# RMS-norm statistics for selected (group, norm) pairs: broadcast column sums on TensorE, row-wise root on ScalarE, sliced reciprocal on VectorE, with the planner and semaphores to match

A Trainium2 kernel in raw Bass, reviewed for correctness before it was run.

## The reference

~~~python
import jax, jax.numpy as jnp
from jax import lax
import numpy as np
D_MODEL = 1024
BATCH = 1
SEQ = 128
DEPTH = 2
DEC_BATCH = 1
DEC_SEQ = 1024
PAST_LEN = 128
GRID_W = 64
MIXER_ORDER = ('rglru', 'pool')
N_MIXERS = len(MIXER_ORDER)
D_RNN = D_MODEL
N_LRU_BLOCKS = 4
LRU_BLOCK = D_RNN // N_LRU_BLOCKS
CONV_W = 4
CONV_LEFT = 2
LRU_C = 8.0
POOL_WINDOWS = (2, 4, 8, 16)
N_POOL_GROUPS = len(POOL_WINDOWS)
POOL_GROUP = D_MODEL // N_POOL_GROUPS
D_FF = -(-8 * D_MODEL // (3 * 256)) * 256
N_MOD = 6
EPS = 1e-6
POS_THETA = 10000.0
kernel_name = 'hybrid_rglru_pool_diffusion_step'
def rms_norm(x, g):
    x32 = x.astype(jnp.float32)
    y = x32 * lax.rsqrt(jnp.mean(x32 * x32, axis=-1, keepdims=True) + EPS)
    return (y * g.astype(jnp.float32)).astype(x.dtype)
def modulation(cond, w, b):
    m = jax.nn.silu(cond) @ w + b
    return jnp.split(m[:, None, :], N_MOD, axis=-1)
def grid_pos_emb(t_len, dtype):
    rows = t_len // GRID_W
    r = jnp.repeat(jnp.arange(rows), GRID_W)
    col = jnp.tile(jnp.arange(GRID_W), rows)
    quarter = D_MODEL // 4
    omega = 1.0 / (POS_THETA ** (jnp.arange(quarter, dtype=jnp.float32) / quarter))
    def emb(p):
        ang = p.astype(jnp.float32)[:, None] * omega[None, :]
        return jnp.concatenate([jnp.sin(ang), jnp.cos(ang)], axis=-1)
    return jnp.concatenate([emb(r), emb(col)], axis=-1).astype(dtype)
def centred_depthwise_conv(u, w, b):
    t_len = u.shape[1]
    up = jnp.pad(u, ((0, 0), (CONV_LEFT, CONV_W - 1 - CONV_LEFT), (0, 0)))
    y = up[:, 0:t_len] * w[0]
    for k in range(1, CONV_W):
        y = y + up[:, k:k + t_len] * w[k]
    return y + b
def _lin_combine(left, right):
    a1, b1 = left
    a2, b2 = right
    return a1 * a2, a2 * b1 + b2
def rglru_direction(u, wa, ba, wx, bx, lam, h0, reverse):
    bsz, t_len, _ = u.shape
    u32 = u.astype(jnp.float32)
    ub = u32.reshape(bsz, t_len, N_LRU_BLOCKS, LRU_BLOCK)
    ra = jnp.einsum('btnd,nde->btne', ub, wa.astype(jnp.float32)).reshape(bsz, t_len, D_RNN)
    ix = jnp.einsum('btnd,nde->btne', ub, wx.astype(jnp.float32)).reshape(bsz, t_len, D_RNN)
    r = jax.nn.sigmoid(ra + ba.astype(jnp.float32))
    i = jax.nn.sigmoid(ix + bx.astype(jnp.float32))
    log_a = -LRU_C * r * jax.nn.softplus(-lam.astype(jnp.float32))
    a = jnp.exp(log_a)
    b = jnp.sqrt(-jnp.expm1(2.0 * log_a)) * (i * u32)
    a_cum, b_cum = lax.associative_scan(_lin_combine, (a, b), reverse=reverse, axis=1)
    h = a_cum * h0.astype(jnp.float32)[:, None, :] + b_cum
    h_last = h[:, 0] if reverse else h[:, -1]
    return h, h_last
def rglru_mixer(h, h0, w_in, conv_w, conv_b, wa, ba, wx, bx, lam, w_out):
    z = h @ w_in
    gate_br, rec = jnp.split(z, 2, axis=-1)
    u = centred_depthwise_conv(rec, conv_w, conv_b)
    hf, sf = rglru_direction(u, wa[0], ba[0], wx[0], bx[0], lam[0], h0[:, 0], False)
    hb, sb = rglru_direction(u, wa[1], ba[1], wx[1], bx[1], lam[1], h0[:, 1], True)
    mixed = (hf + hb) * jax.nn.gelu(gate_br.astype(jnp.float32))
    y = mixed.astype(h.dtype) @ w_out
    return y, jnp.stack([sf, sb], axis=1).astype(h.dtype)
def centred_window_mean(u32, win):
    t_len = u32.shape[1]
    cs = jnp.pad(jnp.cumsum(u32, axis=1), ((0, 0), (1, 0), (0, 0)))
    t = jnp.arange(t_len)
    lo = jnp.clip(t - win // 2, 0, t_len)
    hi = jnp.clip(t + win // 2, 0, t_len)
    cnt = (hi - lo).astype(jnp.float32)
    return (cs[:, hi] - cs[:, lo]) / cnt[None, :, None]
def pool_mixer(h, pool_w, pool_b, pool_scale):
    bsz, t_len, _ = h.shape
    groups = h.astype(jnp.float32).reshape(bsz, t_len, N_POOL_GROUPS, POOL_GROUP)
    pooled = jnp.stack(
        [centred_window_mean(groups[:, :, gi], win) - groups[:, :, gi]
         for gi, win in enumerate(POOL_WINDOWS)], axis=2)
    y = jnp.einsum('btgc,gcd->btgd', pooled, pool_w.astype(jnp.float32)).reshape(bsz, t_len, D_MODEL)
    y = (y + pool_b.astype(jnp.float32)) * pool_scale.astype(jnp.float32)
    return y.astype(h.dtype)
def swiglu(h, w_in, w_out):
    gate, up = jnp.split(h @ w_in, 2, axis=-1)
    return (jax.nn.silu(gate) * up) @ w_out
def layer_forward(x, cond, p, h0):
    sh1, sc1, g1, sh2, sc2, g2 = modulation(cond, p['mod_w'], p['mod_b'])
    h = rms_norm(x, p['mix_pre_g']) * (1.0 + sc1) + sh1
    state = None
    if p['kind'] == 'rglru':
        y, state = rglru_mixer(h, h0, p['w_in'], p['conv_w'], p['conv_b'], p['gate_a_w'], p['gate_a_b'],
                               p['gate_x_w'], p['gate_x_b'], p['lam'], p['w_out'])
    else:
        y = pool_mixer(h, p['pool_w'], p['pool_b'], p['pool_scale'])
    x = x + g1 * rms_norm(y, p['mix_post_g'])
    h = rms_norm(x, p['ffn_pre_g']) * (1.0 + sc2) + sh2
    x = x + g2 * rms_norm(swiglu(h, p['ffn_w_in'], p['ffn_w_out']), p['ffn_post_g'])
    return x, state
def setup_inputs(seed: int = 0) -> dict:
    key = jax.random.key(seed)
    ks = iter(jax.random.split(key, 48))
    d = D_MODEL
    def nrm(shape, scale):
        return jax.random.normal(next(ks), shape, jnp.float32) * scale
    def gain(shape):
        return 1.0 + nrm(shape, 0.05)
    def lru_lambda():
        u = jax.random.uniform(next(ks), (2, D_RNN), jnp.float32, 0.9, 0.999)
        a0 = u ** (1.0 / LRU_C)
        return jnp.log(a0) - jnp.log1p(-a0)
    inp = {}
    inp['x_prompt'] = nrm((BATCH, SEQ, d), 1.0)
    inp['x_sample'] = nrm((DEC_BATCH, DEC_SEQ, d), 1.0)
    inp['state_l0_rglru'] = nrm((DEC_BATCH, 2, D_RNN), 0.5)
    inp['c'] = nrm((DEC_BATCH, d), 1.0)
    inp['c_ctx'] = nrm((d,), 1.0)
    inp['l0_mod_w'] = nrm((d, N_MOD * d), 0.5 * d ** -0.5)
    inp['l0_mod_b'] = nrm((N_MOD * d,), 0.01)
    inp['l0_mix_pre_g'] = gain((d,))
    inp['l0_mix_post_g'] = gain((d,))
    inp['l0_w_in'] = nrm((d, 2 * D_RNN), d ** -0.5)
    inp['l0_conv_w'] = nrm((CONV_W, D_RNN), CONV_W ** -0.5)
    inp['l0_conv_b'] = nrm((D_RNN,), 0.01)
    inp['l0_gate_a_w'] = nrm((2, N_LRU_BLOCKS, LRU_BLOCK, LRU_BLOCK), LRU_BLOCK ** -0.5)
    inp['l0_gate_a_b'] = nrm((2, D_RNN), 0.01)
    inp['l0_gate_x_w'] = nrm((2, N_LRU_BLOCKS, LRU_BLOCK, LRU_BLOCK), LRU_BLOCK ** -0.5)
    inp['l0_gate_x_b'] = nrm((2, D_RNN), 0.01)
    inp['l0_lambda'] = lru_lambda()
    inp['l0_w_out'] = nrm((D_RNN, d), D_RNN ** -0.5)
    inp['l0_ffn_pre_g'] = gain((d,))
    inp['l0_ffn_post_g'] = gain((d,))
    inp['l0_ffn_w_in'] = nrm((d, 2 * D_FF), d ** -0.5)
    inp['l0_ffn_w_out'] = nrm((D_FF, d), D_FF ** -0.5)
    inp['l1_mod_w'] = nrm((d, N_MOD * d), 0.5 * d ** -0.5)
    inp['l1_mod_b'] = nrm((N_MOD * d,), 0.01)
    inp['l1_mix_pre_g'] = gain((d,))
    inp['l1_mix_post_g'] = gain((d,))
    inp['l1_pool_w'] = nrm((N_POOL_GROUPS, POOL_GROUP, POOL_GROUP), POOL_GROUP ** -0.5)
    inp['l1_pool_b'] = nrm((d,), 0.01)
    inp['l1_pool_scale'] = gain((d,))
    inp['l1_ffn_pre_g'] = gain((d,))
    inp['l1_ffn_post_g'] = gain((d,))
    inp['l1_ffn_w_in'] = nrm((d, 2 * D_FF), d ** -0.5)
    inp['l1_ffn_w_out'] = nrm((D_FF, d), D_FF ** -0.5)
    return inp
def reference(x_prompt, x_sample, state_l0_rglru, c, c_ctx,
              l0_mod_w, l0_mod_b, l0_mix_pre_g, l0_mix_post_g, l0_w_in, l0_conv_w, l0_conv_b,
              l0_gate_a_w, l0_gate_a_b, l0_gate_x_w, l0_gate_x_b, l0_lambda, l0_w_out,
              l0_ffn_pre_g, l0_ffn_post_g, l0_ffn_w_in, l0_ffn_w_out,
              l1_mod_w, l1_mod_b, l1_mix_pre_g, l1_mix_post_g, l1_pool_w, l1_pool_b, l1_pool_scale,
              l1_ffn_pre_g, l1_ffn_post_g, l1_ffn_w_in, l1_ffn_w_out):
    layers = [
        dict(kind=MIXER_ORDER[0 % N_MIXERS], mod_w=l0_mod_w, mod_b=l0_mod_b,
             mix_pre_g=l0_mix_pre_g, mix_post_g=l0_mix_post_g, w_in=l0_w_in,
             conv_w=l0_conv_w, conv_b=l0_conv_b, gate_a_w=l0_gate_a_w, gate_a_b=l0_gate_a_b,
             gate_x_w=l0_gate_x_w, gate_x_b=l0_gate_x_b, lam=l0_lambda, w_out=l0_w_out,
             ffn_pre_g=l0_ffn_pre_g, ffn_post_g=l0_ffn_post_g,
             ffn_w_in=l0_ffn_w_in, ffn_w_out=l0_ffn_w_out),
        dict(kind=MIXER_ORDER[1 % N_MIXERS], mod_w=l1_mod_w, mod_b=l1_mod_b,
             mix_pre_g=l1_mix_pre_g, mix_post_g=l1_mix_post_g, pool_w=l1_pool_w,
             pool_b=l1_pool_b, pool_scale=l1_pool_scale,
             ffn_pre_g=l1_ffn_pre_g, ffn_post_g=l1_ffn_post_g,
             ffn_w_in=l1_ffn_w_in, ffn_w_out=l1_ffn_w_out),
    ]
    cached_states = {0: state_l0_rglru}
    y_prompt = x_prompt
    ctx_cond = c_ctx[None, :]
    new_states = {}
    for i in range(DEPTH):
        p = layers[i]
        h0 = jnp.zeros((y_prompt.shape[0], 2, D_RNN), y_prompt.dtype) if p['kind'] == 'rglru' else None
        y_prompt, st = layer_forward(y_prompt, ctx_cond, p, h0)
        if st is not None:
            new_states[i] = st
    y_sample = x_sample + grid_pos_emb(x_sample.shape[1], x_sample.dtype)[None]
    for i in range(DEPTH):
        p = layers[i]
        h0 = cached_states[i] if p['kind'] == 'rglru' else None
        y_sample, _ = layer_forward(y_sample, c, p, h0)
    return (y_prompt, y_sample, new_states[0])
_drawn_inputs = setup_inputs
def setup_inputs(seed=0):
    import zlib
    import numpy as np
    out = dict(_drawn_inputs(seed))
    spreads = {}
    factors = {'state_l0_rglru': 8.0,
     'l0_mix_post_g': 4.17,
     'l0_gate_a_b': 36.849,
     'l0_gate_x_b': 8.0,
     'l0_ffn_pre_g': 3.031,
     'l0_ffn_post_g': 3.997,
     'l1_mod_b': 4.097,
     'l1_mix_pre_g': 4.377,
     'l1_mix_post_g': 4.257,
     'l1_pool_b': 35.158,
     'l1_pool_scale': 3.825,
     'l1_ffn_pre_g': 3.297,
     'l1_ffn_post_g': 4.248}
    for name, (base, spread) in spreads.items():
        noise = np.random.default_rng([zlib.crc32(name.encode()), seed]).standard_normal(out[name].shape)
        drawn = base * np.exp(spread * noise) if base else spread * noise
        out[name] = __import__('jax').numpy.asarray(drawn.astype(out[name].dtype))
    for name, factor in factors.items():
        out[name] = (out[name] * factor).astype(out[name].dtype)
    return out
~~~

## The kernel before

This version passed the check below.

Parts that the change does not touch are left out, as marked.

~~~python
from contextlib import ExitStack
import numpy as np
import concourse.bass as bass
from concourse import mybir
F32 = mybir.dt.float32
F32R = mybir.dt.float32r
ALU = mybir.AluOpType
ACT = mybir.ActivationFunctionType
P = 128
D = 1024
KT = D // P
CTX = 128
LAT = 1024
T = CTX + LAT
NG = 3
GT = T // NG
DFF = 2816
HB = 2
NB = DFF // (HB * P)
NLB = 4
GRID_W = 64
GRID_H = LAT // GRID_W
WINDOWS = (2, 4, 8, 16)
EPS = 1e-6
GC = 2048
PAD = 8
GU = GT + PAD
UNEVEN = ((0, GU), (GU, 2 * GT + PAD), (2 * GT + PAD, T))
EVEN = tuple((g * GT, (g + 1) * GT) for g in range(NG))
SRC = 3 * PAD + GT
CP, LP = 2, CTX + 5
RL = T + 8
CTX_C, LAT_C = 1, 0
V_C, V_CCTX, V_CONVW, V_CONVB, V_BA, V_BX, V_LAM, V_STATE, V_POOLB = 0, 8, 16, 48, 56, 72, 88, 104, 120
V_GAIN, V_PSCALE = 128, 192
V_MODB = 200
NV = 296
G_MIXPRE, G_MIXPOST, G_FFNPRE, G_FFNPOST = 0, 8, 16, 24
C_ID, C_EDGE = 0, P
EDGES = [(w, w // 2, w // 2 - 1) for w in WINDOWS]
NC = C_EDGE + sum(a + b for _, a, b in EDGES)
NPOS = 4 * GRID_H + 4 * GRID_W
FIRST_MODS = 8
FIRST_SUM = 16
STAGED = 6
X_AHEAD = 6
MOD_TURNS = [2, 6, 3, 7, 0, 4, 1, 5]
FIRST_PARTS = MOD_TURNS[0::2]
STAGE_SLOT = [1, 2, 0, 3, 4, 5]
ROW_BANKS = [(7, 2 * P)] + [(i % 2, 0) for i in range(FIRST_MODS - 1)]
TURN_BANKS = (7, 2, 3, 7)
TURN, TURN_BACK = 6, 7
TAIL = 2
# ... lines 54 to 64 left out
STEPS = [[(0, (0, 1)), (0, (2,))] + together(range(1, NB - TURN)) + snake(list(range(NB - TURN, NB))),
         snake(list(range(TURN_BACK))) + together(range(TURN_BACK, NB - TAIL)) + snake(list(range(NB - TAIL, NB)))]
SNAKE = NB - TURN + 1
LATER_MODS = [(0, 22), (0, 23)] + [(1, m) for m in range(24)]
STEP_MODS = {(0, 1): [(0, 20), (0, 21)]}
# ... lines 70 to 72 left out
POOL_AFTER = {(0, SNAKE + 11): 0, (1, 1): 1, (1, 6): 2}
FINAL = [[max(s for s, (b, groups) in enumerate(steps) if g in groups) for g in range(NG)] for steps in STEPS]
WOUT_LOADS = (0, 1, 2, 3, 0, 1)
WOUT_TURNS = ((0, 1, 2, 3), (1, 2, 3, 4), (2, 3, 4, 5))
# ... lines 77 to 99 left out
MIX_PHASES = [("rec", 0), ("rec", 1), ("gates", 0), ("rec", 2), ("gates", 1), ("rec", 3), ("gates", 2),
              ("branch", 0), ("gates", 3), ("branch", 1), ("branch", 2), ("branch", 3)]
MODS_BEHIND = {("rec", 2): (8, 9), ("gates", 1): (9, 10), ("rec", 3): (10, 11), ("gates", 2): (11, 12),
               ("branch", 0): (12, 13), ("gates", 3): (13, 14), ("branch", 1): (14, 15), ("branch", 2): (15, 16),
               ("branch", 3): (16, 17)}
STREAM = stream_order()
Q = {item: q for q, item in enumerate(STREAM)}
WEIGHT = {item: w for w, item in enumerate(i for i in STREAM if i[0] != "mod")}
MOD = {item: STAGED + m for m, item in enumerate(i for i in STREAM if i[0] == "mod")}
# ... lines 109 to 115 left out
LANDED = landed_values()
FILLS = {(0, 0): [("rec", 2, 0, 0), ("rec", 2, 0, 1)],
# ... lines 118 to 133 left out
UNITS = mixer_units()
UNIT = {u: p for p, u in enumerate(UNITS)}
UNIT_END = {}
for _u, _p in UNIT.items():
    UNIT_END[_u[:2]] = _p + 1
P_TOTAL = len(UNITS)
# ... lines 140 to 146 left out
P_BANK, P_FREE = unit_banks()
UNITS_ON = [max(p + 1 for p in range(P_TOTAL) if P_BANK[p] == b) for b in range(8)]
O_XIN = 0
O_WOUT = O_XIN + 2 * T // P
# ... lines 151 to 170 left out
PAIR, OUT, PRODUCTS = product_order()
BESIDE = (4, 5, 0, 1, 4, 5, 4, 5)
LAST_BESIDE = (4, 5, 0, 1, 2, 3, 4, 5)
POOL_BANKS = (4, 5, 2, 3, 4, 5, 2, 3)
# ... lines 175 to 188 left out
OUT_BANK = out_banks()
# ... lines 190 to 203 left out
OUT_FREE, OUT_AFTER_PAIR, PAIR_FREE = free_counts()
POOL_OUTS = [OUT["pool", g, m] for g in range(NG) for m in range(KT)]
W_OUTS = range(O_WOUT, O_FFN0)
FRESH = [OUT[1, s, g, m] for s, (b, groups) in enumerate(STEPS[1]) for g in groups
         if all(g not in before for _, before in STEPS[1][:s]) for m in range(KT)]
ADDED = {n: i + 1 for i, n in enumerate(n for n in range(len(OUT_BANK)) if n not in POOL_OUTS and n not in W_OUTS
# ... lines 210 to 216 left out
def cols(layer, s, g):
    return UNEVEN[g] if layer == 0 and s >= SNAKE else EVEN[g]
def norm_cols(g, n):
    return UNEVEN[g] if n in UNEVEN_NORMS else EVEN[g]
def norm_tiles(width):
# ... lines 222 to 243 left out
AT = product_times()
AT_PRODUCT = {"gate": 3 * KT * (GT + 32) / 2400, "out": 3 * HB * (GT + 32) / 2400}
AT_WOUT = [AT["out", n] - AT_PRODUCT["gate"] for n in W_OUTS]
def merged(times, chains):
# ... lines 248 to 250 left out
    def upto(t):
        while heads:
# ... lines 253 to 256 left out
            if next(chain, "end") == "end":
                assert not left, (left, chain)
                del heads[n]
    return upto
# ... lines 261 to 263 left out
ENDLESS = 1e9
FIRST_END = 200.0
LAST_BEGIN = AT["gate", PAIR[1, len(STEPS[1]) - 2, 1, 0]] - AT_PRODUCT["gate"]
PLACES = range(0, KT, 2)
# ... lines 268 to 274 left out
    later = [WEIGHT[i] for i in STREAM[Q["down", layer, own(layer, s)] + 1:] if i[0] != "mod"]
    return later[:3 if (layer, s) in POOL_AFTER else 2]
SPLIT_HI, SPLIT_LO, SMALL, TAKE, FOLD = 2.0, 4.6, 0.3, 1.2, 1.0
FIRST_DVE, FIRST_MARGIN, BESIDE_POOL, LATE = 0.5, 1.0, 0.35, 1.0
OP = {"DVE": 0.7, "ACT": 0.6, "POOL": 1.1}
MOD_SUM, COEFS, SUM, ROOT, SPREAD, TURN_Y, LANDING, PE_MARGIN = 7.7, 4.0, 1.5, 1.7, 1.2, 1.2, 9.0, 1.5
def feed_forward_work():
    work, hooks = [], []
    for i, n in enumerate(W_OUTS):
        hooks += places(AT_WOUT[i])
        work.append(("ACT", ("take", n), AT["out", n], TAKE))
    for w, t in J1_SPLITS.items():
        low = ("DVE", 2.2) if w in DVE_SPLITS else ("POOL", SPLIT_LO)
# ... lines 288 to 292 left out
    for layer in range(2):
        for s in range(len(STEPS[layer])):
# ... lines 295 to 303 left out
            for g in groups:
                for j in range(HB):
                    k = PAIR[layer, s, g, j]
                    t = AT["up", k]
                    for at in (AT["gate", k] - AT_PRODUCT["gate"], AT["gate", k]):
                        hooks += places(at) if at < FIRST_END or at >= LAST_BEGIN else [at]
                    one = FIRST_DVE if not FIRST_END <= t < LAST_BEGIN else OP["DVE"]
                    work += [("ACT", ("silu", k), AT["gate", k], OP["ACT"]), ("DVE", ("mul", k), t, one),
                             ("ACT", ("hi", k), t + 0.8, OP["ACT"]), ("DVE", ("lo", k), t + 1.6, one)]
# ... lines 313 to 316 left out
            for w in next_granules(layer, s):
# ... lines 318 to 325 left out
                else:
                    before = [v for v in next_granules(layer, s)[:i] if v in ON_POOL]
                    at = 9.0 if (layer, s) in POOL_AFTER else 1.5 + SPLIT_HI + SPLIT_LO * len(before)
                    work.append(("POOL", ("split", w), t + at, SPLIT_LO))
            outs = [(n, True) for g in groups for n in range(OUT[layer, s, g, 0], OUT[layer, s, g, KT - 1] + 1)]
            if (layer, s) in POOL_AFTER:
                outs += [(OUT["pool", POOL_AFTER[layer, s], m], False) for m in range(KT)]
            for i, (n, added) in enumerate(outs):
                if not 0 < i < 4 or AT["out", n] >= LAST_BEGIN:
                    hooks.append(AT["out", n] - AT_PRODUCT["out"])
                if n in FRESH:
                    work.append(("ACT", ("add", n), AT["out", n], OP["ACT"]))
                elif added:
                    work.append(("DVE", ("add", n), AT["out", n], FIRST_DVE if not FIRST_END <= AT["out", n] < LAST_BEGIN else OP["DVE"]))
    return work, hooks
def planned():
# ... lines 342 to 358 left out
            while i < len(spans) and spans[i][0] < t + cost:
                t = max(t, spans[i][1])
                i += 1
            spans.insert(i, (t, t + cost))
        mine.append(t)
        return t + cost
    def norm(chain, g, squared):
        added = squared[0]
        for m in range(1, KT):
            added = put(("POOL", chain, g), max(added, squared[m]), OP["POOL"])
        summed = put(("PE", chain, g), added, SUM)
        begun = put(("DVE", chain, g), summed, SMALL)
        root = put(("ACT", chain, g), begun, ROOT)
        return put(("PE", chain, g), root, SPREAD)
    def squares(chain, g, tiles):
        return [put(("ACT", chain, g), t, OP["ACT"]) for t in tiles]
    def post(chain, g, spread):
        fine = chain in ("first", "last")
# ... lines 377 to 391 left out
    for m in range(FIRST_SUM + 2, 20):
        t = put(("DVE", "mods", 0), 0.0, MOD_SUM)
        folded.append(put(("PE", "mods", 0), t, FOLD))
    scale = put(("DVE", "mods", 0), folded[-1], 2 * SMALL)
    chain = "first"
    spread, landed = {}, {}
# ... lines 398 to 401 left out
    def first_residual(g):
        ends = post(chain, g, max(landed[g], spread[g]))
        sq = squares(chain, g, ends)
        put(("ACT", chain, g), ends[-1], 0.1)
        spread[g] = max(scale, norm(chain, g, sq))
    def first_split(g):
        hi = []
# ... lines 409 to 495 left out
UNEVEN_NORMS = (3, 4)
DOWN_LATER = 17.5
MIXED_T = (0.1, 10.6)
# ... lines 499 to 504 left out
LAST_SPLITS = [WEIGHT[kind, 1, len(STEPS[1]) - 1] for kind in ("gate", "up", "down")]
LATE_UP = 16.0
# ... lines 507 to 520 left out
HALVES, AFTER_POOL = halves()
DVE_SPLITS = [*[WEIGHT["w_out", i] for i in range(2, 6)], WEIGHT["gate", 0, 0], WEIGHT["up", 0, 0]]
ON_DVE = sorted([0, 4, 5, 6, 7, 8, 9, *DVE_SPLITS, *HALVES, *AFTER_POOL, LAST_SPLITS[-1]])
ON_POOL = [w for w in range(len(WEIGHT)) if w not in ON_DVE]
def program(nc, a, scratch_x, scratch_h, consts, outs):
    ctx = ExitStack()
    at = [(nc.sbuf_base + 31) // 32 * 32]
    def place(name, shape, dt, offset):
        return nc.alloc_sbuf_tensor_at(name, shape, dt, offset=offset)
    def region(nbytes):
        here = at[0]
        at[0] += (nbytes + 31) // 32 * 32
# ... lines 533 to 551 left out
    rec = place("rec", [P, 2, RL], F32, r_y + 6 * T * 4)
    r_z = region(7 * T * 4)
    lru_a = place("lru_a", [P, 2, T], F32, r_z)
    lru_i = place("lru_i", [P, 2, T], F32, r_z + 2 * T * 4)
# ... lines 556 to 573 left out
    states_t = place("states_t", [16, P], F32, r_z + 6 * T * 4)
    acc = place("acc", [P, 2, GU], F32, r_z + 7 * T * 4 - 2 * GU * 4)
    assert 4 * SRC * 4 + (NG - 1) * KT * 2 * PAD * 4 <= 7 * T * 4 - 2 * HB * T * 4 - 4 * GU * 4
    const = place("const", [P, NC], F32, region(NC * 4))
    ones = place("ones", [P, P], F32, region(P * 4))
    vec = place("vec", [P, NV], F32, region(NV * 4))
    cond = place("cond", [P, KT, 2], F32, region(KT * 2 * 4))
    modv = place("modv", [P, 2, 48, 2], F32, region(2 * 96 * 4))
    coef = place("coef", [P, 2, 4, KT, 2], F32, region(2 * 4 * KT * 2 * 4))
    lam = place("lam", [P, 6, 16], F32, region(6 * 16 * 4))
    var = place("var", [P, NG, 4], F32, region(NG * 4 * 4))
    states = place("states", [P, 16], F32, region(16 * 4))
    assert at[0] <= nc.sbuf_usable_end, at[0] - nc.sbuf_usable_end
    ident = const[:, C_ID:C_ID + P]
    neg_rate, half_rate = lam[:, 4, :], lam[:, 5, :]
    with ctx:
        bank = [ctx.enter_context(nc.psum_tensor(f"bank{i}", [P, 512], F32)) for i in range(8)]
        NORM_BANK, MOD_BANK, T_BANK = 6, 7, 7
        def sem(name):
            return ctx.enter_context(nc.semaphore(name))
# ... lines 594 to 620 left out
        acc_ready = [sem(f"acc_ready{g}") for g in range(NG)]
        sum_ready = [sem(f"sum_ready{g}") for g in range(NG)]
        var_ready = [sem(f"var_ready{g}") for g in range(NG)]
        spread_ready = [sem(f"spread_ready{g}") for g in range(NG)]
# ... lines 625 to 692 left out
        def mod_sums(m):
            return (mod_sum_branch if m < FIRST_SUM + 2 else mod_sum_norms)[:, m % 2]
        def norm_bank(g, n):
            if n == 0:
                return (NORM_BANK, 4, 5)[g]
            if (g, n) == (NG - 1, LAST_NORM):
                return LAST_SUM_BANK
            return MOD_BANK if n in ALTERNATE_NORMS and g == 1 else NORM_BANK
        def y_rows(n):
            t, half = 3 * (n // 6) + n % 3, n // 3 % 2
            rows = outs[0][0] if t == 0 else outs[1][0, (t - 1) * P:t * P, :]
            return rows[:, 4 * half * P:4 * (half + 1) * P]
        def norm_squares_of(g, n):
            t0, t1 = norm_cols(g, n)
            return first_squares if n == 1 else wide[:, :, t0:t1]
        block = ctx.enter_context(nc.Block())
# ... lines 709 to 798 left out
        def _(pe):
            def parts(w, x):
                return (w[0], x[0]), (w[0], x[1]), (w[1], x[0])
            def product(out, weights, moving, ks, between={}, start=True, stop=True):
                last = None
                steps = [(k, part) for k in ks for part in range(3)]
# ... lines 805 to 843 left out
            def mod_fold(m):
                item = next(x for x, n in MOD.items() if n == m)
                pe.wait_ge(mod_summed, 2 * (m - FIRST_SUM + 1))
                for j in range(2):
                    for c in range(2):
                        col = P * item[1] + 4 * item[2] + 2 * j + c
                        last = pe.matmul(bank[MOD_BANK][:, col:col + 1], mod_sums(m)[:, c, j * P:(j + 1) * P],
                                         ones[:, 0:1], start=True, stop=True)
                last.then_inc(mod_done, 1)
            sums, spreads, held = [0] * NG, [0] * NG, {}
            def norm_sum(g):
                n = sums[g]
                b = norm_bank(g, n)
                if (g, n) == (0, 1):
                    pe.wait_ge(states_out, 1)
                pe.wait_ge(acc_ready[g], n + 1)
                if b in held:
                    other, count = held[b]
                    pe.wait_ge(rstd_used[other], count)
                held[b] = g, n + 1
                t0, t1 = norm_cols(g, n)
                halves = [g % 2]
                if (g, n) == (NG - 1, LAST_NORM):
                    pe.wait_ge(last_pair_added, 1)
                    halves = [0, 1]
                for c, (start, _) in enumerate(norm_tiles(t1 - t0)):
                    for half in halves:
                        last = pe.matmul(bank[b][:, c:c + 1], acc[:, half, start:start + P], ones[:, 0:1],
                                         start=half == halves[0], stop=half == halves[-1])
                last.then_inc(sum_ready[g], 1)
                sums[g] += 1
            def norm_spread(g):
                n = spreads[g]
                pe.wait_ge(rstd_ready[g], n + 1)
                t0, t1 = norm_cols(g, n)
                for c, (start, new) in enumerate(norm_tiles(t1 - t0)):
                    last = pe.matmul(bank[norm_bank(g, n)][:, SPREAD_AT + new:SPREAD_AT + start + P],
                                     var[:, g, c:c + 1].to_broadcast([P, P]), ident[:, new - start:P],
                                     start=True, stop=True)
                last.then_inc(spread_ready[g], 1)
                spreads[g] += 1
            def out_bank(n):
                if OUT_FREE[n]:
# ... lines 887 to 1073 left out
                if (layer, s) in POOL_AFTER:
                    pool_out(POOL_AFTER[layer, s], upto)
            def mod_folds():
                for m in range(FIRST_SUM, 20):
                    yield
                    mod_fold(m)
            def first_norms(g):
                for norm in range(2):
                    yield
                    norm_sum(g)
                    yield
                    norm_spread(g)
            def junction(g):
                for norm in range(4):
                    yield
                    norm_sum(g)
                    yield
                    norm_spread(g)
            def turn_y(n):
                g, half, t = n // 6, n // 3 % 2, 3 * (n // 6) + n % 3
                pe.wait_ge(x_new[g], KT * 3 + 4 * (half + 1))
                b = bank[BESIDE_BANK if n == TURN_BESIDE else LATE_TURNS.get(n, T_BANK)]
                if n and n not in LATE_TURNS:
                    pe.wait_ge(t_freed, n)
                for c in range(4):
                    last = pe.transpose(b[:, c * P:(c + 1) * P], y[:, 4 * half + c, t * P:(t + 1) * P], ident)
                last.then_inc(t_ready, 1)
            def last_norm(g):
                yield
                norm_sum(g)
                yield
                norm_spread(g)
                for i in range(6 if g < NG - 2 else 2):
                    yield
                    turn_y(6 * g + i)
            def last_group():
                def turn(b, src, done):
                    for c in range(4):
# ... lines 1112 to 1126 left out
                pe.wait_ge(out_taken, len(ADDED))
                norm_sum(NG - 1)
                pe.wait_ge(y_scaled, 4)
                for i in range(3):
# ... lines 1131 to 1135 left out
                for i in range(3, 6):
                    if i == 5:
                        pe.wait_ge(var_ready[NG - 1], LAST_NORM + 1)
                    turn_scaled(i)
                    pe.wait_ge(last_x_copied, i - 1)
# ... lines 1141 to 1156 left out
        def _(act):
# ... lines 1158 to 1173 left out
            act.wait_ge(lam_abs, 1)
            act.activation(lam[:, 1, :], lam[:, 0, :], ACT.Exp, scale=-1.0).then_inc(lam_exp, 1)
            def split_hi(w):
                item = next(x for x, n in WEIGHT.items() if n == w)
# ... lines 1178 to 1184 left out
                act.activation(w_hi[:, slot(w), :], raw[:, q % 2, :], ACT.Copy).then_inc(w_hi_ready, 1)
            stats = [0] * NG
            squared = [0] * NG
            def square(g, m):
                n = squared[g] // KT
                t0, t1 = norm_cols(g, n)
                act.activation(norm_squares_of(g, n)[:, m], y[:, m, t0:t1], ACT.Square).then_inc(squares[g], 1)
                squared[g] += 1
            def norm_squares(g, sem_of, count):
                for m in range(KT):
                    act.wait_ge(sem_of, count(m))
                    square(g, m)
            def norm_root(g):
                n = stats[g]
                t0, t1 = norm_cols(g, n)
                tiles = len(norm_tiles(t1 - t0))
                act.wait_ge(var_ready[g], n + 1)
                act.activation(var[:, g, 0:tiles], var[:, g, 0:tiles], ACT.Sqrt).then_inc(rstd_ready[g], 1)
                stats[g] += 1
            affines = [0] * NG
            def norm_hi(g, parts=range(4)):
                for part in parts:
                    affines[g] += 1
                    act.wait_ge(affine_ready[g], affines[g])
                    v = slice(2 * part, 2 * part + 2)
                    act.activation(group(mv_hi, g)[:, v], group(wide, g)[:, v], ACT.Copy).then_inc(mv_hi_done[g], 1)
            news = [0] * NG
            stores = [0] * NG
            def store_x(g, v=None):
                t0, t1 = v or EVEN[g]
                act.dma_start(scratch_x[:, :, t0:t1], y[:, :, t0:t1]).then_inc(x_stored[g], 16)
                stores[g] += 1
            def load_x(g, free, count, v=None, beside=None):
                t0, t1 = v or EVEN[g]
                act.wait_ge(x_stored[g], 16 * stores[g])
                if beside is not None:
                    act.wait_ge(x_stored[beside], 16 * stores[beside])
                act.wait_ge(free, count)
                act.dma_start(x_old[:, :, t0:t1], scratch_x[:, :, t0:t1]).then_inc(x_loaded[g], 16)
            def new_square(g, m):
                act.wait_ge(x_new[g], KT * news[g] + m + 1)
                square(g, m)
            def hi_shifted(g, layer, k):
                affines[g] += 1
                act.wait_ge(affine_ready[g], affines[g])
                for t0, t1, c in segments(EVEN[g]):
                    ins = act.activation(mv_hi[:, k, t0:t1], wide[:, k, t0:t1], ACT.Identity,
                                         bias=modv[:, layer, 24 + k, c:c + 1])
                ins.then_inc(mv_hi_done[g], 1)
            def copy_row(i):
# ... lines 1235 to 1338 left out
            def gates(n, j):
                pair = 2 * n + j
                p = UNIT["gates", n, j, 0, 0, 0]
                for i, (_, _, _, d, x, g) in enumerate(gate_units(n, j)):
# ... lines 1343 to 1347 left out
                    act.activation(dst[:, d, g * GT:(g + 1) * GT], bank[P_BANK[p + i]][:, 0:GT], ACT.Sigmoid,
                                   bias=vec[:, bias + col:bias + col + 1]).then_inc(p_freed, 1)
                if j == 1 and n < NLB - 1:
                    u_split_hi(n + 1, 0)
# ... lines 1352 to 1366 left out
                for d in range(2):
                    act.activation(lru_m[:, d, :], lru_m[:, d, :], ACT.Sqrt).then_inc(gates_ready, 1)
            act.wait_ge(pads_ready, 1)
            evacuate_together("rec", 0)
# ... lines 1371 to 1508 left out
            def junction(g):
# ... lines 1510 to 1533 left out
                for m in range(KT):
# ... lines 1535 to 1541 left out
                    act.activation(group(y, g)[:, m], bank[OUT_BANK[n]][:, 0:GT], ACT.Identity,
                                   bias=vec[:, V_POOLB + m:V_POOLB + m + 1],
                                   scale=vec[:, V_PSCALE + m:V_PSCALE + m + 1]).then_inc(pool_taken, 1)
                    if m % 2:
                        for i in (m - 1, m):
# ... lines 1547 to 1575 left out
            def scale_last(m):
# ... lines 1577 to 1579 left out
                act.activation(group(wide, 1)[:, m], group(y, NG - 1)[:, m], ACT.Copy,
                               scale=coef[:, 1, 3, m, LAT_C:LAT_C + 1]).then_inc(y_scaled, 1)
            def last_group():
                def copy_residual(i):
# ... lines 1584 to 1597 left out
            def last_norm(g):
                yield
                load_x(g, pair_ready, pairs_end(1, g))
                for m in range(KT):
                    yield
                    if g == NG - 1 and m == 0:
                        act.activation(var[:, g, 3:4], ones[:, 0:1], ACT.Sqrt)
                    last_square(1, g, m)
                    for i in SCALED_BEHIND.get(m, []) if g == NG - 1 else []:
# ... lines 1607 to 1624 left out
        def _(dve):
            steps = [0]
            def link(ins):
                steps[0] += 1
                ins.then_inc(dve_step, 1)
                dve.wait_ge(dve_step, steps[0])
            dve.memset(ones[:, :], 1.0).then_inc(ones_ready, 1)
            def mod_take(layer, t0, t1, used, b=MOD_BANK):
                dve.wait_ge(mod_done, used)
                c0 = P * layer
                b0 = V_MODB + 48 * layer
                link(dve.tensor_tensor(
                    modv[:, layer, t0:t1, :],
# ... lines 1638 to 1657 left out
            def gain(layer, which):
                c0 = V_GAIN + 32 * layer + which
                return vec[:, c0:c0 + KT].unsqueeze(2).to_broadcast([P, KT, 2])
            def scale_coef(layer, n, tile, which, ks=slice(0, KT)):
                link(dve.scalar_tensor_tensor(out=coef[:, layer, n, ks],
                                              in0=modv[:, layer, tile + ks.start:tile + ks.stop, :], scalar=1.0,
                                              in1=gain(layer, which)[:, ks], op0=ALU.add, op1=ALU.mult))
            def gate_coef(layer, n, tile, which):
                link(dve.tensor_tensor(coef[:, layer, n], modv[:, layer, tile:tile + KT, :], gain(layer, which),
                                       ALU.mult))
            stats, begun = [0] * NG, [0] * NG
            def norm_begin(g):
                n = begun[g]
                t0, t1 = norm_cols(g, n)
                tiles = len(norm_tiles(t1 - t0))
                dve.wait_ge(sum_ready[g], n + 1)
                link(dve.tensor_scalar(var[:, g, 0:tiles], bank[norm_bank(g, n)][:, 0:tiles], 1.0 / D, EPS, ALU.mult, ALU.add))
                dve.reciprocal(var[:, g, 0:tiles], var[:, g, 0:tiles]).then_inc(var_ready[g], 1)
                begun[g] += 1
            def norm_stats(g):
                n = stats[g]
                if begun[g] == n:
                    norm_begin(g)
                dve.wait_ge(spread_ready[g], n + 1)
                stats[g] += 1
            def rstd(g):
                t0, t1 = norm_cols(g, stats[g] - 1)
                return bank[norm_bank(g, stats[g] - 1)][:, SPREAD_AT:SPREAD_AT + t1 - t0]
            def mark(ins):
                steps[0] += 1
                ins.then_inc(dve_step, 1)
                return steps[0]
            def times_rstd(out, g):
                for m in range(KT):
                    ins = dve.tensor_tensor(group(out, g)[:, m], group(y, g)[:, m], rstd(g), ALU.mult)
                ins.then_inc(rstd_used[g], 1)
                dve.wait_ge(rstd_used[g], stats[g])
            loads = [0] * NG
            def post_norm(g, layer, n):
# ... lines 1697 to 1699 left out
                dve.wait_ge(x_loaded[g], 16 * loads[g])
                v = norm_cols(g, stats[g] - 1)
                r = rstd(g)
                done = None
                for m in range(KT + 1):
# ... lines 1705 to 1713 left out
                    if m:
                        if m < KT and (layer, n) in ((0, 1), (1, 3)):
                            yield
                        if done is None:
                            dve.wait_ge(rstd_used[g], stats[g])
                        else:
                            dve.wait_ge(dve_step, done)
# ... lines 1721 to 1823 left out
            link(dve.tensor_scalar(lam[:, 3, :], lam[:, 1, :], 2.0, None, ALU.add))
            dve.reciprocal(lam[:, 3, :], lam[:, 3, :]).then_inc(lam_inverse, 1)
            def norm_lo(g, part, done):
                dve.wait_ge(mv_hi_done[g], done)
# ... lines 1828 to 1952 left out
            for g in range(NG):
                dve.wait_ge(p_freed, UNIT["branch", 3, 1, g] + 1)
                for j in range(2):
                    v = slice(g * GT, (g + 1) * GT)
                    k = MIXED_AT[6 + j]
                    dve.tensor_tensor(mixed[:, k, v], mixed[:, k, v], h_sum[:, j, v], ALU.mult
# ... lines 1959 to 1981 left out
                split(("w_out", 2))
                split(("w_out", 3))
                mixed_los(2)
                for item in (("w_out", 4), ("w_out", 5), ("gate", 0, 0), ("up", 0, 0)):
                    split(item)
            def first_norms(g):
                yield
                norm_begin(g)
                yield from post_norm(g, 0, 1)
                yield
                norm_begin(g)
                yield from pre_norm_split(g, 0, 2, 24)
            def ffn_hidden(layer, s, g, js=range(HB), upto=lambda t: None):
                t0, t1 = cols(layer, s, g)
                for j in js:
                    k = PAIR[layer, s, g, j]
                    upto(DUE.get(("DVE", "mul", k)))
# ... lines 1999 to 2006 left out
            def ffn_add(layer, s, g, upto=lambda t: None):
                before = written_before(layer, s, g)
                t0, t1 = cols(layer, s, g)
                for m in range(KT):
                    n = OUT[layer, s, g, m]
                    dst, src = y[:, m, t0:t1], bank[OUT_BANK[n]][:, 0:t1 - t0]
                    if before is None:
# ... lines 2014 to 2017 left out
                        dve.tensor_copy(dst, src).then_inc(out_taken, 1)
                    elif n not in FRESH:
                        upto(DUE.get(("DVE", "add", n)))
                        dve.wait_ge(out_ready, n + 1)
# ... lines 2022 to 2070 left out
            def windows(g, k, i):
                b, w = i % 2, WINDOWS[k // 2]
                size = (SRC, 2 * PAD + GT, 2 * PAD + GT)[g]
                yield
                if i or g:
# ... lines 2076 to 2078 left out
                while span < w:
                    if span > 1:
                        yield
                    size -= span
                    link(dve.tensor_tensor(pool_sum[:, t, 0:size], src[:, 0:size], src[:, span:span + size], ALU.add))
                    src, span, t = pool_sum[:, t], span * 2, 1 - t
                yield
                e0 = C_EDGE + sum(x + z for v, x, z in EDGES if v < w)
                left, right = w // 2, w // 2 - 1
                if g == 0:
                    parts = [(PAD, 0, CTX, True, True), (2 * PAD + CTX, CTX, GT - CTX, True, False)]
                else:
                    parts = [(PAD, g * GT, GT, False, g == NG - 1)]
                ins = None
                for s0, t0, n, at_left, at_right in parts:
# ... lines 2094 to 2097 left out
                    if at_right and right:
                        ins = dve.tensor_tensor(src[:, first + n - right:first + n], src[:, first + n - right:first + n],
                                                const[:, e0 + left:e0 + left + right], ALU.mult)
                if ins is not None:
                    link(ins)
                for s0, t0, n, _, _ in parts:
                    first = s0 - w // 2
                    ins = dve.scalar_tensor_tensor(out=wide[:, k, t0:t0 + n], in0=src[:, first:first + n], scalar=1.0 / w,
                                                   in1=pool_src[:, b, s0:s0 + n], op0=ALU.mult, op1=ALU.subtract)
                ins.then_inc(pooled[g], 1)
            def junction(g):
                yield
                norm_begin(g)
                yield from post_norm(g, 0, 3)
                if g != 1:
                    yield
                    if g == 0:
                        for b in range(2):
                            dve.memset(pool_src[:, b, 0:PAD], 0.0)
                            ins = dve.memset(pool_src[:, b, PAD + CTX:2 * PAD + CTX], 0.0)
                    else:
                        dve.wait_ge(pooled[1], KT)
                        for b in range(2):
                            ins = dve.memset(pool_src[:, b, PAD + GT:2 * PAD + GT], 0.0)
                    ins.then_inc(pool_pads, 1)
                yield
                norm_begin(g)
                products = norm_product(g)
                next(products)
                for _ in range(3):
                    yield
                    next(products)
                for i in range(KT + 1):
                    if i < KT:
                        if i + 3 < KT:
                            yield
                            next(products, None)
                        yield from windows(g, i, i)
                    if i:
                        yield
                        dve.wait_ge(pool_hi_done[g], i)
                        v = EVEN[g]
                        dve.tensor_tensor(mv_lo[:, i - 1, v[0]:v[1]], wide[:, i - 1, v[0]:v[1]],
                                          mv_hi[:, i - 1, v[0]:v[1]].bitcast(F32), ALU.subtract
                                          ).then_inc(pool_ready[g], 1)
                yield
                norm_begin(g)
                yield from post_norm(g, 1, 1)
                yield
                norm_begin(g)
                yield from pre_norm_split(g, 1, 2, 24)
            def last_norm(g):
                yield
                norm_begin(g)
                yield from post_norm(g, 1, 3)
            def last_group():
                g = NG - 1
                dve.wait_ge(squares[g], KT * (LAST_NORM + 1))
                dve.wait_ge(sum_ready[1], LAST_NORM + 1)
                dve.tensor_tensor(acc[:, 1, 0:GT], group(wide, g)[:, KT - 2], group(wide, g)[:, KT - 1], ALU.add
                                  ).then_inc(last_pair_added, 1)
                norm_begin(g)
                dve.wait_ge(w_lo_dve, len(ON_DVE))
                dve.wait_ge(w_lo_pool, len(ON_POOL))
                dve.wait_ge(rstd_ready[g], LAST_NORM + 1)
                for i in range(6):
                    dve.wait_ge(last_y_turned, i + 1)
# ... lines 2165 to 2181 left out
        def _(pool):
# ... lines 2183 to 2187 left out
            def split_lo(w):
# ... lines 2189 to 2191 left out
                pool.tensor_tensor(w_lo[:, slot(w), :], raw[:, q % 2, :], w_hi[:, slot(w), :].bitcast(F32),
                                   ALU.subtract).then_inc(w_lo_pool, 1)
            sums = [0] * NG
            acc_held = {}
            def acc_tile(g, m):
                n = sums[g]
                t0, t1 = norm_cols(g, n)
                tiles, out = norm_squares_of(g, n), acc[:, g % 2, 0:t1 - t0]
                tile = [wout_tile(g, i) if n == 1 else i for i in (0, m)]
                pool.wait_ge(squares[g], KT * n + m + 1)
                if m == 1 and g % 2 in acc_held:
                    other, count = acc_held[g % 2]
                    pool.wait_ge(sum_ready[other], count)
                ins = pool.tensor_tensor(out, tiles[:, tile[0]] if m == 1 else out, tiles[:, tile[1]], ALU.add)
                if m == (KT - 3 if (g, n) == (NG - 1, LAST_NORM) else KT - 1):
                    ins.then_inc(acc_ready[g], 1)
                    sums[g] += 1
                    acc_held[g % 2] = g, n + 1
                else:
# ... lines 2211 to 2280 left out
NEXT_GRANULES = {("rec", 0): [], ("rec", 1): [2, 3], ("gates", 0, 0): [4], ("gates", 0, 1): [5], ("gates", 1, 0): [6],
                 ("gates", 1, 1): [7], ("gates", 2, 0): [8], ("gates", 2, 1): [9], ("gates", 3, 0): [],
                 ("gates", 3, 1): [10], ("branch", 1): [11], ("branch", 2): [12], ("branch", 3): [13]}
WEIGHTS = set(WEIGHT.values())
MIXED_AT = [6, 7, 0, 1, 2, 3, 4, 5]
MIXED_PARTS = ((0, 2), (2, 6), (6, 8))
HI_BEFORE_FFN = 4 + len(MIXED_PARTS)
SPLIT_LAG = 4
ALTERNATE_NORMS = (1, 2, 3, 4, 5, 6)
SPREAD_AT = 8
LAST_NORM = 7
Y_BANKS = (0, 1, 2, 3, 4, 5)
X_BANKS = (7, 6, 7, 6, 7, 6)
LAST_SUM_BANK = 5
LATE_TURNS = {9: 7, 10: 6, 11: 0}
TURN_BESIDE, BESIDE_BANK = 8, 3
SCALED_BEHIND = {4: [0], 5: [1], 7: [2, 3]}
# ... lines 2298 to 2304 left out
SUM_AFTER_PAIR, FOLD_AFTER = after_pairs(0), after_pairs(2)
COEFS_AFTER = PAIR[0, SNAKE + 4, 0, 0]
LAST_COEFS_AFTER = PAIR[1, 3 * TURN_BACK, 0, 0]
DUE, TIMES = planned()
# ... lines 2309 to 2328 left out
STAGE_DMAS = (9, 9, 2)
def constants():
# ... lines 2331 to 2340 left out
    out = np.concatenate([np.eye(P), np.tile(np.array(edge)[None], (P, 1)), emb(GRID_H), emb(GRID_W)], axis=1)
    return np.ascontiguousarray(out.astype(np.float32))
_INS = ['x_prompt', 'x_sample', 'state_l0_rglru', 'c', 'c_ctx', 'l0_mod_w', 'l0_mod_b', 'l0_mix_pre_g',
# ... lines 2344 to 2347 left out
_OUTS = [(1, CTX, D), (1, LAT, D), (1, 2, D)]
def kernel(**inputs):
# ... lines 2350 to 2353 left out
    for name in _INS:
        arrays[f"in_{name}"] = np.ascontiguousarray(inputs[name])
        aps[name] = nc.dram_tensor(f"in_{name}", arrays[f"in_{name}"].shape, F32, kind="ExternalInput").ap()
    arrays["in_constants"] = constants()
    consts = nc.dram_tensor("in_constants", arrays["in_constants"].shape, F32, kind="ExternalInput").ap()
    scratch_x = nc.dram_tensor("residual", [P, KT, T], F32).ap()
    scratch_h = nc.dram_tensor("recurrence", [P, KT, T], F32).ap()
    outs = [nc.dram_tensor(f"out_{i}", shape, F32, kind="ExternalOutput").ap() for i, shape in enumerate(_OUTS)]
# ... lines 2362 to 2365 left out
~~~

## The change

For the fourteen norms listed in `ROWS`, the sum over partitions and its broadcast to all partitions become one fp32 matmul with an all-ones stationary matrix. ScalarE then takes `sqrt(sum / D + eps)` from PSUM into the `acc` tile, which is free by then, and VectorE writes the reciprocal back to the PSUM columns where consumers already read `rstd`. This removes the second TensorE visit (`norm_spread`) and one engine hop from the norm's critical path. The reciprocal is cut into four pieces so that feed-forward work can go between them, and the planner models the new sequence.

~~~diff
--- before.py
+++ after.py
@@ -277,8 +277,10 @@
 SPLIT_HI, SPLIT_LO, SMALL, TAKE, FOLD = 2.0, 4.6, 0.3, 1.2, 1.0
 FIRST_DVE, FIRST_MARGIN, BESIDE_POOL, LATE = 0.5, 1.0, 0.35, 1.0
 OP = {"DVE": 0.7, "ACT": 0.6, "POOL": 1.1}
 MOD_SUM, COEFS, SUM, ROOT, SPREAD, TURN_Y, LANDING, PE_MARGIN = 7.7, 4.0, 1.5, 1.7, 1.2, 1.2, 9.0, 1.5
+INVERSES, INVERSE = 4, 0.6
+ROWS = [(0, 3), (0, 4), (0, 5), (0, 7), (1, 1), (1, 3), (1, 4), (1, 5), (1, 6), (1, 7), (2, 3), (2, 4), (2, 5), (2, 6)]
 def feed_forward_work():
     work, hooks = [], []
     for i, n in enumerate(W_OUTS):
         hooks += places(AT_WOUT[i])
@@ -361,13 +363,20 @@
                 i += 1
             spans.insert(i, (t, t + cost))
         mine.append(t)
         return t + cost
+    norms = [1] * NG
     def norm(chain, g, squared):
+        norms[g] += 1
         added = squared[0]
         for m in range(1, KT):
             added = put(("POOL", chain, g), max(added, squared[m]), OP["POOL"])
         summed = put(("PE", chain, g), added, SUM)
+        if (g, norms[g] - 1) in ROWS:
+            t = put(("ACT", chain, g), summed, ROOT)
+            for _ in range(INVERSES):
+                t = put(("DVE", chain, g), t, INVERSE)
+            return t
         begun = put(("DVE", chain, g), summed, SMALL)
         root = put(("ACT", chain, g), begun, ROOT)
         return put(("PE", chain, g), root, SPREAD)
     def squares(chain, g, tiles):
@@ -581,8 +590,9 @@
     modv = place("modv", [P, 2, 48, 2], F32, region(2 * 96 * 4))
     coef = place("coef", [P, 2, 4, KT, 2], F32, region(2 * 4 * KT * 2 * 4))
     lam = place("lam", [P, 6, 16], F32, region(6 * 16 * 4))
     var = place("var", [P, NG, 4], F32, region(NG * 4 * 4))
+    eps = place("eps", [P, 1], F32, region(4))
     states = place("states", [P, 16], F32, region(16 * 4))
     assert at[0] <= nc.sbuf_usable_end, at[0] - nc.sbuf_usable_end
     ident = const[:, C_ID:C_ID + P]
     neg_rate, half_rate = lam[:, 4, :], lam[:, 5, :]
@@ -697,8 +707,13 @@
                 return (NORM_BANK, 4, 5)[g]
             if (g, n) == (NG - 1, LAST_NORM):
                 return LAST_SUM_BANK
             return MOD_BANK if n in ALTERNATE_NORMS and g == 1 else NORM_BANK
+        def spread_count(g, n):
+            return sum((g, v) not in ROWS for v in range(n + 1))
+        def spread_of(g, n):
+            t0, t1 = norm_cols(g, n)
+            return bank[norm_bank(g, n)][:, SPREAD_AT:SPREAD_AT + t1 - t0]
         def y_rows(n):
             t, half = 3 * (n // 6) + n % 3, n // 3 % 2
             rows = outs[0][0] if t == 0 else outs[1][0, (t - 1) * P:t * P, :]
             return rows[:, 4 * half * P:4 * (half + 1) * P]
@@ -861,8 +876,14 @@
                     other, count = held[b]
                     pe.wait_ge(rstd_used[other], count)
                 held[b] = g, n + 1
                 t0, t1 = norm_cols(g, n)
+                if (g, n) in ROWS:
+                    pe.matmul(spread_of(g, n), ones[:, :], acc[:, g % 2, 0:t1 - t0], start=True, stop=True
+                              ).then_inc(sum_ready[g], 1)
+                    sums[g] += 1
+                    spreads[g] += 1
+                    return
                 halves = [g % 2]
                 if (g, n) == (NG - 1, LAST_NORM):
                     pe.wait_ge(last_pair_added, 1)
                     halves = [0, 1]
@@ -1076,20 +1097,20 @@
             def mod_folds():
                 for m in range(FIRST_SUM, 20):
                     yield
                     mod_fold(m)
+            def norm_turns(g):
+                yield
+                norm_sum(g)
+                if (g, sums[g] - 1) not in ROWS:
+                    yield
+                    norm_spread(g)
             def first_norms(g):
                 for norm in range(2):
-                    yield
-                    norm_sum(g)
-                    yield
-                    norm_spread(g)
+                    yield from norm_turns(g)
             def junction(g):
                 for norm in range(4):
-                    yield
-                    norm_sum(g)
-                    yield
-                    norm_spread(g)
+                    yield from norm_turns(g)
             def turn_y(n):
                 g, half, t = n // 6, n // 3 % 2, 3 * (n // 6) + n % 3
                 pe.wait_ge(x_new[g], KT * 3 + 4 * (half + 1))
                 b = bank[BESIDE_BANK if n == TURN_BESIDE else LATE_TURNS.get(n, T_BANK)]
@@ -1098,12 +1119,9 @@
                 for c in range(4):
                     last = pe.transpose(b[:, c * P:(c + 1) * P], y[:, 4 * half + c, t * P:(t + 1) * P], ident)
                 last.then_inc(t_ready, 1)
             def last_norm(g):
-                yield
-                norm_sum(g)
-                yield
-                norm_spread(g)
+                yield from norm_turns(g)
                 for i in range(6 if g < NG - 2 else 2):
                     yield
                     turn_y(6 * g + i)
             def last_group():
@@ -1196,8 +1214,14 @@
                     square(g, m)
             def norm_root(g):
                 n = stats[g]
                 t0, t1 = norm_cols(g, n)
+                if (g, n) in ROWS:
+                    act.wait_ge(sum_ready[g], n + 1)
+                    act.activation(acc[:, g % 2, 0:t1 - t0], spread_of(g, n), ACT.Sqrt, scale=1.0 / D, bias=eps[:, 0:1]
+                                   ).then_inc(rstd_ready[g], 1)
+                    stats[g] += 1
+                    return
                 tiles = len(norm_tiles(t1 - t0))
                 act.wait_ge(var_ready[g], n + 1)
                 act.activation(var[:, g, 0:tiles], var[:, g, 0:tiles], ACT.Sqrt).then_inc(rstd_ready[g], 1)
                 stats[g] += 1
@@ -1627,8 +1651,9 @@
             def link(ins):
                 steps[0] += 1
                 ins.then_inc(dve_step, 1)
                 dve.wait_ge(dve_step, steps[0])
+            dve.memset(eps[:, :], EPS)
             dve.memset(ones[:, :], 1.0).then_inc(ones_ready, 1)
             def mod_take(layer, t0, t1, used, b=MOD_BANK):
                 dve.wait_ge(mod_done, used)
                 c0 = P * layer
@@ -1673,13 +1698,28 @@
                 dve.wait_ge(sum_ready[g], n + 1)
                 link(dve.tensor_scalar(var[:, g, 0:tiles], bank[norm_bank(g, n)][:, 0:tiles], 1.0 / D, EPS, ALU.mult, ALU.add))
                 dve.reciprocal(var[:, g, 0:tiles], var[:, g, 0:tiles]).then_inc(var_ready[g], 1)
                 begun[g] += 1
+            def norm_inverse(g, n):
+                if (g, n) not in ROWS:
+                    yield
+                    norm_begin(g)
+                    return
+                t0, t1 = norm_cols(g, n)
+                out, size = spread_of(g, n), GT // INVERSES
+                for i in range(INVERSES):
+                    yield
+                    if i == 0:
+                        dve.wait_ge(rstd_ready[g], n + 1)
+                    v = slice(i * size, t1 - t0 if i == INVERSES - 1 else (i + 1) * size)
+                    ins = dve.reciprocal(out[:, v], acc[:, g % 2, v])
+                ins.then_inc(var_ready[g], 1)
+                begun[g] += 1
             def norm_stats(g):
                 n = stats[g]
                 if begun[g] == n:
                     norm_begin(g)
-                dve.wait_ge(spread_ready[g], n + 1)
+                dve.wait_ge(*((var_ready[g], n + 1) if (g, n) in ROWS else (spread_ready[g], spread_count(g, n))))
                 stats[g] += 1
             def rstd(g):
                 t0, t1 = norm_cols(g, stats[g] - 1)
                 return bank[norm_bank(g, stats[g] - 1)][:, SPREAD_AT:SPREAD_AT + t1 - t0]
@@ -1984,13 +2024,11 @@
                 mixed_los(2)
                 for item in (("w_out", 4), ("w_out", 5), ("gate", 0, 0), ("up", 0, 0)):
                     split(item)
             def first_norms(g):
-                yield
-                norm_begin(g)
+                yield from norm_inverse(g, 1)
                 yield from post_norm(g, 0, 1)
-                yield
-                norm_begin(g)
+                yield from norm_inverse(g, 2)
                 yield from pre_norm_split(g, 0, 2, 24)
             def ffn_hidden(layer, s, g, js=range(HB), upto=lambda t: None):
                 t0, t1 = cols(layer, s, g)
                 for j in js:
@@ -2105,10 +2143,9 @@
                     ins = dve.scalar_tensor_tensor(out=wide[:, k, t0:t0 + n], in0=src[:, first:first + n], scalar=1.0 / w,
                                                    in1=pool_src[:, b, s0:s0 + n], op0=ALU.mult, op1=ALU.subtract)
                 ins.then_inc(pooled[g], 1)
             def junction(g):
-                yield
-                norm_begin(g)
+                yield from norm_inverse(g, 3)
                 yield from post_norm(g, 0, 3)
                 if g != 1:
                     yield
                     if g == 0:
@@ -2119,10 +2156,9 @@
                         dve.wait_ge(pooled[1], KT)
                         for b in range(2):
                             ins = dve.memset(pool_src[:, b, PAD + GT:2 * PAD + GT], 0.0)
                     ins.then_inc(pool_pads, 1)
-                yield
-                norm_begin(g)
+                yield from norm_inverse(g, 4)
                 products = norm_product(g)
                 next(products)
                 for _ in range(3):
                     yield
@@ -2139,17 +2175,14 @@
                         v = EVEN[g]
                         dve.tensor_tensor(mv_lo[:, i - 1, v[0]:v[1]], wide[:, i - 1, v[0]:v[1]],
                                           mv_hi[:, i - 1, v[0]:v[1]].bitcast(F32), ALU.subtract
                                           ).then_inc(pool_ready[g], 1)
-                yield
-                norm_begin(g)
+                yield from norm_inverse(g, 5)
                 yield from post_norm(g, 1, 1)
-                yield
-                norm_begin(g)
+                yield from norm_inverse(g, 6)
                 yield from pre_norm_split(g, 1, 2, 24)
             def last_norm(g):
-                yield
-                norm_begin(g)
+                yield from norm_inverse(g, 7)
                 yield from post_norm(g, 1, 3)
             def last_group():
                 g = NG - 1
                 dve.wait_ge(squares[g], KT * (LAST_NORM + 1))
@@ -2200,9 +2233,9 @@
                 tile = [wout_tile(g, i) if n == 1 else i for i in (0, m)]
                 pool.wait_ge(squares[g], KT * n + m + 1)
                 if m == 1 and g % 2 in acc_held:
                     other, count = acc_held[g % 2]
-                    pool.wait_ge(sum_ready[other], count)
+                    pool.wait_ge((var_ready if (other, count - 1) in ROWS else sum_ready)[other], count)
                 ins = pool.tensor_tensor(out, tiles[:, tile[0]] if m == 1 else out, tiles[:, tile[1]], ALU.add)
                 if m == (KT - 3 if (g, n) == (NG - 1, LAST_NORM) else KT - 1):
                     ins.then_inc(acc_ready[g], 1)
                     sums[g] += 1
~~~

## The check

The check is the build for the chip, then a run in the instruction-level simulator with its race detector on. The run must end, and the outputs must be finite and agree with the reference within bounds. The ways it can end:

A. it passes
B. a data race: two accesses to the same memory (SBUF, PSUM or DRAM) that nothing orders, a PSUM bank conflict among them
C. a semaphore race: a wait that different increments can meet, or an increment or clear that is not ordered with a wait and can change what the wait sees
D. deadlock or hang: instructions wait on each other for ever, whether the build finds the cycle, the simulator stops, or the run times out
E. NaN or inf turns up in an output or on the way
F. wrong values: finite, but they differ from the reference by more than the check allows
G. a read of memory that was never written or still holds another tile's data, or an access out of bounds
H. the build refuses the kernel: no space, an operand or instruction that the hardware rules do not allow, or a check of the builder such as low-precision accumulation
I. the chip stops the program with an error

## The review, before the run

**`acc` lifetime.** In a row norm POOL writes `acc[:, g % 2]`, PE reads it, ACT overwrites it and DVE reads it.
- POOL to PE is ordered by `acc_ready[g]`, PE to ACT by `act.wait_ge(sum_ready[g], n + 1)`, and ACT to DVE by `dve.wait_ge(rstd_ready[g], n + 1)`.
- The next POOL writer now waits on `var_ready` when the previous holder is in `ROWS`. `var_ready` rises only on the last reciprocal piece.
- Groups 0 and 2 share half 0. `acc_held` records the previous holder, and those chains are several feed-forward steps apart.
- DVE itself waited on `rstd_ready[1]` and read that half in `norm_inverse(1, 7)`, and `norm_stats` then waits on `var_ready[1]`, which closes this if `last_norm(1)` has drained before `last_group`. `last_group` shows no yields and follows the chains.

**Semaphore counts.**
- `sum_ready`, `rstd_ready` and `var_ready` still rise once per norm on either path, so `n + 1` stays right, including PE's `var_ready[NG - 1], LAST_NORM + 1`.
- `spread_ready` rises only for norms outside `ROWS`. `spread_count` counts exactly those, for example 4 for (2,7). The other visible waits do not use it.
- PE advances both `sums` and `spreads` in the row branch, so a later `norm_spread` has the right index.
- Each of these semaphores keeps a single incrementing engine.

**PSUM banks.**
- The matmul writes columns 8 to at most 8 + 392 = 400 of 512, within one bank.
- The order PE write, ACT read, DVE write, DVE read is chained. `norm_stats` waits on `var_ready` before DVE reads its own result, which closes the same-engine read-after-write.
- The next norm in the bank waits on `rstd_used` through `held`, which also covers ACT's read.
- `start=True` clears written-bits for the whole bank, but mod folds are single start/stop products, so no open group is lost.

**Bank 7 at (1,1).** This place deserves the least trust. The wide write now happens at `norm_sum`, not after DVE's `norm_begin`. Bank 7 has no earlier holder in `held`, so there is no `rstd_used` wait.
- Folds 16 to 19 leave columns 64..79 for `mod_take`, and the new write covers 8..391.
- The planner puts DVE sums 18 and 19 at about 16–32 µs and the coefficients right after the last fold, at about 34 µs. Group 0's `w_out` alone takes about 33 µs, and the last square, POOL's last add and `norm_sum(0, 1)` come after it, so `norm_begin(0, 1)` is planned at about 39 µs.
- So `mod_take` precedes `norm_begin(0, 1)` on DVE. Norm (0,1) is not a row norm, so PE passes `norm_spread(0, 1)`, and its `rstd_ready` wait, before `norm_sum(1, 1)`. That orders the read before the overwrite.
- The old sum already wrote the same bank there. Later group-1 norms descend from later DVE adds through squares and `acc_ready`.

**Planner against generators.** A row norm has 1 PE put and 1 yield in `norm_turns`, 1 ACT put, and 4 DVE puts and 4 yields in `norm_inverse`. The other path has 2, 1 and 1. `norms = [1] * NG` gives n = 1 on the first call, matching `norm_inverse(g, 1)`. Planned times respect the new dependency, so no cyclic order appears. POOL's new wait on DVE points to an earlier norm.

**Shapes and coverage.** Pieces are 96, 96, 96 and the remainder, which covers widths 376, 384 and 392. Every column that ACT or DVE reads has been written. `ones` as stationary and `acc` as moving give the partition sum on every output row.

**`eps`.** Its memset carries no increment, but it precedes the `ones` memset on the same engine. PE's use of `ones` orders it before ACT. Other memset groups also signal on the last one only.

**Space.** `eps` takes 32 more bytes per partition under the `sbuf_usable_end` assert. The full layout is not shown, so a small risk remains.

**Numerics.** The reciprocal of the square root replaces the square root of the reciprocal, all fp32, with the mean and eps unchanged. The difference is far below the bounds.

Chances: A 83%, B 6%, C 1%, D 4%, E 1%, F 2%, G 0.5%, H 2%, I 0.5%.

Forecast: A.

## The result

The version passed the check. It also gave the right result on a Trainium2 chip.

## Which parts matter

Each of these was run through the same check:

- the change without its part at lines 865 to 1105 (from `halves = [g % 2]`) of the kernel before: was refused by the build ("IndexError: list index out of range /   line 1084, in ffn_step: ffn_in(layer, s, g, j, gate_norms=as_split(2 + layer, g) if fresh and j == 0 else {}, upto=upto) /   line 1035, in ffn_in: upto(AT["gate", k])")
- the change without its part at lines 1681 to 2110 (from `dve.wait_ge(spread_ready[g], n + 1)`) of the kernel before: was refused by the build ("AssertionError: ([113.75999999999993, 114.25999999999993, 114.75999999999993], <generator object program.<locals>._.<locals>.first_norms at 0x7f2e557d3d30>) /   line 2214, in _: ffn_step(layer, s, upto) /   line 2085, in ffn_step: ffn_hidden(layer, s, g, js=[j], upto=upto)")

## Why

**Planner and generators.** The two runs with a part left out bear on this place. For a row norm `norm` now plans one TensorE time (`summed`), one ScalarE time and `INVERSES` = 4 VectorE times. The generators yield to match: `norm_turns` once on TensorE, `norm_inverse` four times on VectorE.

Without the TensorE part, the generators again yield twice per norm. The build stopped with "IndexError: list index out of range" at `upto(AT["gate", k])`, which fits a list one time short per row norm. Without the VectorE part that starts at `norm_stats`, `first_norms` yielded once where four times were planned. The build stopped with three times left over: `[113.75999999999993, 114.25999999999993, 114.75999999999993]`. Among the first norms only (1,1) is in `ROWS`, so its four planned pieces account for the surplus of three. The times themselves are 0.5 apart, not `INVERSE`'s 0.6, so they appear to be later times of the same chain. Both miscounts were refused by the build, before any instruction ran.

**`acc` as the root's home.** After TensorE has read the sums, ScalarE writes the root over them and VectorE reads it in pieces. The chain is `acc_ready`, then `act.wait_ge(sum_ready[g], n + 1)`, then `dve.wait_ge(rstd_ready[g], n + 1)`. The next POOL writer of that half waits on `(var_ready if (other, count - 1) in ROWS else sum_ready)[other]`. For a row norm `var_ready` rises only after the fourth piece. Leaving `sum_ready` there could let POOL write, where no other dependency orders it, while ScalarE or VectorE still used the half. That variant was not run.

**Counts.** `sum_ready`, `rstd_ready` and `var_ready` still rise once per norm, so `n + 1` holds. `spread_ready` skips the row norms, and `norm_stats` waits for `spread_count(g, n)` on the other path. With the old `n + 1` there, a norm after a row norm would wait for a count that never comes, since no group has that many norms outside `ROWS`. TensorE's row branch also advances `spreads[g]`, so the next `norm_spread` takes the right index. These single slips were not run.

**The PSUM columns.** The matmul fills columns 8 to at most 399 of 512, inside one bank. TensorE waits on `rstd_used[other]` through `held` before a norm sum reuses a bank that an earlier norm held. ScalarE reads before `rstd_ready`, and VectorE writes only after it, over columns ScalarE has finished with. The four pieces are 96, 96, 96 and 88, 96 or 104 columns, so widths 376, 384 and 392 are covered.

**The last norm.** (2,7) is outside `ROWS`. `last_group` calls `norm_begin(g)` directly and sums both halves of `acc`, and both stay on the old path. For half 1, the order rests on VectorE's own reads for (1,7) coming earlier in its program, with `norm_stats` waiting for `var_ready`; the calls that would show this are left out above.

**`eps`.** Its memset stands before `dve.memset(ones[:, :], 1.0).then_inc(ones_ready, 1)` on the same engine. ScalarE first needs it after a row-norm matmul that uses `ones`.

**Not settled by the lines.** Bank 7 holds both the folds and most of group 1's norms, and a row norm's wide write now comes at the sum turn. The visible lines do not show what keeps later folds apart from norms (1,3) to (1,6). The pass, with the race detector on and the values checked, found no fault there.

## On a chip

The version also gave the right result on a Trainium2 chip, so correctness is not left open for the run reported. The PSUM page of the Trainium skill says that two engines in one bank and quadrant at the same time raise an error or return wrong data; the number of chip runs is not shown, nor is any timing, so whether the shorter norm path saves time is not shown.

## The review in hindsight

The forecast was right. The deciding step was following `acc` through four engines and finding that POOL's wait had moved to `var_ready`, together with the count of yields: "1 PE put and 1 yield in `norm_turns`, 1 ACT put, and 4 DVE puts and 4 yields in `norm_inverse`." The run without the VectorE part, with three times left over, confirms the four against one; the run without the TensorE part fits its side of the count.

There is one real gap. The review named bank 7 as the weakest place but worked it out only for folds 16 to 19 against norm (1,1). By the formula in `mod_fold`, layer 1's folds land in columns 128 to 223 if they take the same path. Those columns lie inside the range that row norms (1,3) to (1,6) write. "Later group-1 norms descend from later DVE adds through squares and `acc_ready`" does not say when those folds were taken. Much of the code that would settle it is left out above.

The sentence "Planned times respect the new dependency, so no cyclic order appears" is also asserted rather than traced. The check bore it out.

## What to carry to other kernels

When a step is taken out of a chain that a static planner also models, count planned times against generator yields on every engine; here both mismatches were caught by the build. When a buffer gets a second use after its old last reader, move the next writer's wait to the new last reader. When one path stops raising a semaphore, find each wait on it and recount. When a write into a shared PSUM bank moves earlier, list every other user of that bank and its quadrants, in whatever columns, not only the nearest.
